# Final residual of the second block: from TensorE transposes into PSUM to a row-major copy made by VectorE block transposes and a DRAM round trip, added at the last evacuation

A Trainium2 kernel in raw Bass, reviewed for correctness before it was run.

## The reference

~~~python
import math
import jax, jax.numpy as jnp
from jax import lax
import numpy as np
D_MODEL = 2048
BATCH = 1
SEQ = 256
DEPTH = 1
MIX_WIDTH = D_MODEL
ATTN_WIDTH = MIX_WIDTH // 2
CONV_WIDTH = MIX_WIDTH - ATTN_WIDTH
N_HEADS = 8
HEAD_DIM = ATTN_WIDTH // N_HEADS
QK_DIM = HEAD_DIM // 2
CONV_K = 3
D_FF = ((8 * D_MODEL + 3 * 256 - 1) // (3 * 256)) * 256
N_BUCKETS = 32
MAX_DISTANCE = 128
Q_BLOCK = 128
NORM_EPS = 1e-6
SUBLN_EPS = 1e-5
IN_COLS = 3 * ATTN_WIDTH + 3 * CONV_WIDTH
def rms_norm(x, g, eps=NORM_EPS):
    xf = x.astype(jnp.float32)
    y = xf * lax.rsqrt(jnp.mean(xf * xf, axis=-1, keepdims=True) + eps)
    return (y * g.astype(jnp.float32)).astype(x.dtype)
def rel_bucket(dist):
    n = jnp.maximum(dist, 0)
    max_exact = N_BUCKETS // 2
    nf = jnp.maximum(n, max_exact).astype(jnp.float32)
    large = max_exact + (jnp.log(nf / max_exact) / math.log(MAX_DISTANCE / max_exact)
                         * (N_BUCKETS - max_exact)).astype(jnp.int32)
    large = jnp.minimum(large, N_BUCKETS - 1)
    return jnp.where(n < max_exact, n, large)
def diff_attention(q, k, v, lam, rel_bias):
    b, s = q.shape[0], q.shape[1]
    nb = s // Q_BLOCK
    scale = QK_DIM ** -0.5
    k_pos = jnp.arange(s, dtype=jnp.int32)
    q_blocks = q.reshape(b, nb, Q_BLOCK, N_HEADS, 2, QK_DIM).transpose(1, 0, 2, 3, 4, 5)
    starts = jnp.arange(nb, dtype=jnp.int32) * Q_BLOCK
    def block(args):
        q_blk, start = args
        q_pos = start + jnp.arange(Q_BLOCK, dtype=jnp.int32)
        dist = q_pos[:, None] - k_pos[None, :]
        bias = jnp.transpose(rel_bias[rel_bucket(dist)], (2, 0, 1)).astype(jnp.float32)
        logits = jnp.einsum('bqhcd,bkhcd->bhcqk', q_blk, k).astype(jnp.float32) * scale
        logits = logits + bias[None, :, None]
        logits = jnp.where(dist >= 0, logits, -jnp.inf)
        p = jax.nn.softmax(logits, axis=-1)
        w = (p[:, :, 0] - lam * p[:, :, 1]).astype(v.dtype)
        return jnp.einsum('bhqk,bkhe->bqhe', w, v)
    o = lax.map(block, (q_blocks, starts))
    return o.transpose(1, 0, 2, 3, 4).reshape(b, s, N_HEADS, HEAD_DIM)
def short_conv(h, w):
    return lax.conv_general_dilated(
        h, w[:, None, :].astype(h.dtype), window_strides=(1,),
        padding=[(CONV_K - 1, 0)], dimension_numbers=('NWC', 'WIO', 'NWC'),
        feature_group_count=h.shape[-1])
def first_inputs(seed: int = 0) -> dict:
    key = jax.random.key(seed)
    ks = jax.random.split(key, 20)
    f32 = jnp.float32
    nrm = lambda k, shape, s: jax.random.normal(k, shape, f32) * s
    gain = lambda k, shape: 1.0 + 0.05 * jax.random.normal(k, shape, f32)
    return {
        "x": jax.random.normal(ks[0], (BATCH, SEQ, D_MODEL), f32),
        "w_in": nrm(ks[1], (DEPTH, D_MODEL, IN_COLS), D_MODEL ** -0.5),
        "w_out": nrm(ks[2], (DEPTH, MIX_WIDTH, D_MODEL), MIX_WIDTH ** -0.5),
        "lambda_q1": nrm(ks[3], (DEPTH, QK_DIM), 0.1),
        "lambda_k1": nrm(ks[4], (DEPTH, QK_DIM), 0.1),
        "lambda_q2": nrm(ks[5], (DEPTH, QK_DIM), 0.1),
        "lambda_k2": nrm(ks[6], (DEPTH, QK_DIM), 0.1),
        "subln_gain": gain(ks[7], (DEPTH, HEAD_DIM)),
        "conv_w": nrm(ks[8], (DEPTH, CONV_K, CONV_WIDTH), CONV_K ** -0.5),
        "conv_norm_gain": gain(ks[9], (DEPTH, CONV_WIDTH)),
        "rel_bias": nrm(ks[10], (N_BUCKETS, N_HEADS), 0.5),
        "w_gate": nrm(ks[11], (DEPTH, D_MODEL, D_FF), D_MODEL ** -0.5),
        "w_up": nrm(ks[12], (DEPTH, D_MODEL, D_FF), D_MODEL ** -0.5),
        "w_down": nrm(ks[13], (DEPTH, D_FF, D_MODEL), D_FF ** -0.5),
        "norm_mix_pre": gain(ks[14], (DEPTH, D_MODEL)),
        "norm_mix_post": gain(ks[15], (DEPTH, D_MODEL)),
        "norm_ffn_pre": gain(ks[16], (DEPTH, D_MODEL)),
        "norm_ffn_post": gain(ks[17], (DEPTH, D_MODEL)),
    }
def first_block(x, w_in, w_out, lambda_q1, lambda_k1, lambda_q2, lambda_k2, subln_gain,
              conv_w, conv_norm_gain, rel_bias, w_gate, w_up, w_down,
              norm_mix_pre, norm_mix_post, norm_ffn_pre, norm_ffn_post):
    b, s, _ = x.shape
    A, C = ATTN_WIDTH, CONV_WIDTH
    split_at = [A, 2 * A, 3 * A, 3 * A + C, 3 * A + 2 * C]
    for l in range(DEPTH):
        lambda_init = 0.8 - 0.6 * math.exp(-0.3 * l)
        hn = rms_norm(x, norm_mix_pre[l])
        proj = hn @ w_in[l]
        q, k, v, gate_b, gate_c, hc = jnp.split(proj, split_at, axis=-1)
        q = q.reshape(b, s, N_HEADS, 2, QK_DIM)
        k = k.reshape(b, s, N_HEADS, 2, QK_DIM)
        v = v.reshape(b, s, N_HEADS, HEAD_DIM)
        lam = (jnp.exp(jnp.sum(lambda_q1[l].astype(jnp.float32) * lambda_k1[l].astype(jnp.float32)))
               - jnp.exp(jnp.sum(lambda_q2[l].astype(jnp.float32) * lambda_k2[l].astype(jnp.float32)))
               + lambda_init)
        a = diff_attention(q, k, v, lam, rel_bias)
        a = rms_norm(a, subln_gain[l], SUBLN_EPS) * (1.0 - lambda_init)
        a = a.reshape(b, s, A)
        c = gate_b * short_conv(gate_c * hc, conv_w[l])
        c = rms_norm(c, conv_norm_gain[l])
        mix = jnp.concatenate([a, c], axis=-1) @ w_out[l]
        x = x + rms_norm(mix, norm_mix_post[l])
        hn = rms_norm(x, norm_ffn_pre[l])
        f = (jax.nn.silu(hn @ w_gate[l]) * (hn @ w_up[l])) @ w_down[l]
        x = x + rms_norm(f, norm_ffn_post[l])
    return x
N_META = 16
HEAD_DIM_2 = 64
RWKV_HEADS = 16
RWKV_WIDTH = RWKV_HEADS * HEAD_DIM_2
FOX_HEADS = 16
FOX_WIDTH = FOX_HEADS * HEAD_DIM_2
DECAY_LORA = 96
AAA_LORA = 96
GATE_LORA = 256
D_FF_2 = -(-8 * D_MODEL // (3 * 256)) * 256
RMS_EPS = 1e-6
GN_EPS = 64e-5
ATTN_SCALE = HEAD_DIM_2 ** -0.5
RWKV_SPLITS = (RWKV_WIDTH, 2 * RWKV_WIDTH, 3 * RWKV_WIDTH,
               3 * RWKV_WIDTH + DECAY_LORA, 3 * RWKV_WIDTH + DECAY_LORA + AAA_LORA)
RWKV_COLS = 3 * RWKV_WIDTH + DECAY_LORA + AAA_LORA + GATE_LORA
FOX_SPLITS = (FOX_WIDTH, 2 * FOX_WIDTH, 3 * FOX_WIDTH)
FOX_COLS = 3 * FOX_WIDTH + FOX_HEADS
N_IN = RWKV_COLS + FOX_COLS + 2 * D_MODEL
F32 = jnp.float32
def _rms(x, g):
    xf = x.astype(F32)
    xf = xf * lax.rsqrt(jnp.mean(xf * xf, axis=-1, keepdims=True) + RMS_EPS)
    return xf.astype(x.dtype) * g
def _wkv7_scan(r, w, k, v, a, b):
    B, L, H, N = r.shape
    def step(S, inp):
        r_t, w_t, k_t, v_t, a_t, b_t = inp
        sa = jnp.einsum('bhvk,bhk->bhv', S, a_t)
        S = (S * w_t[:, :, None, :] + sa[..., None] * b_t[:, :, None, :]
             + v_t[..., None] * k_t[:, :, None, :])
        return S, jnp.einsum('bhvk,bhk->bhv', S, r_t)
    xs = tuple(jnp.swapaxes(t, 0, 1) for t in (r, w, k, v, a, b))
    _, y = lax.scan(step, jnp.zeros((B, H, N, N), F32), xs)
    return jnp.swapaxes(y, 0, 1)
def _rwkv7(z, w0, w2, a0, a2, g2, k_k, k_a, r_k, gn_w, gn_b):
    B, L, _ = z.shape
    r, k, v, wd, ad, gd = jnp.split(z, RWKV_SPLITS, axis=-1)
    w_log = -jax.nn.softplus(-(w0 + jnp.tanh(wd) @ w2).astype(F32)) - 0.5
    decay = jnp.exp(-jnp.exp(w_log))
    a = jax.nn.sigmoid((a0 + ad @ a2).astype(F32))
    g = jax.nn.sigmoid(gd) @ g2
    heads = lambda t: t.reshape(B, L, RWKV_HEADS, HEAD_DIM_2)
    kk = heads((k * k_k).astype(F32))
    kk = kk / jnp.maximum(jnp.sqrt(jnp.sum(kk * kk, axis=-1, keepdims=True)), 1e-12)
    kf = k.astype(F32) * (1.0 + (a - 1.0) * k_a.astype(F32))
    rh, kh, vh, ah, dh = heads(r.astype(F32)), heads(kf), heads(v.astype(F32)), heads(a), heads(decay)
    y = _wkv7_scan(rh, dh, kh, vh, -kk, kk * ah)
    mu = jnp.mean(y, axis=-1, keepdims=True)
    var = jnp.mean(jnp.square(y - mu), axis=-1, keepdims=True)
    y = (y - mu) * lax.rsqrt(var + GN_EPS)
    y = y * gn_w.astype(F32).reshape(RWKV_HEADS, HEAD_DIM_2) + gn_b.astype(F32).reshape(RWKV_HEADS, HEAD_DIM_2)
    y = y + jnp.sum(rh * kh * r_k.astype(F32), axis=-1, keepdims=True) * vh
    return y.reshape(B, L, RWKV_WIDTH).astype(z.dtype) * g
def _fox(z, q_g, k_g, f_bias):
    B, L, _ = z.shape
    q, k, v, fl = jnp.split(z, FOX_SPLITS, axis=-1)
    q = _rms(q.reshape(B, L, FOX_HEADS, HEAD_DIM_2), q_g)
    k = _rms(k.reshape(B, L, FOX_HEADS, HEAD_DIM_2), k_g)
    v = v.reshape(B, L, FOX_HEADS, HEAD_DIM_2)
    log_f = jax.nn.log_sigmoid(fl.astype(F32) + f_bias.astype(F32))
    c = jnp.swapaxes(jnp.cumsum(log_f, axis=1), 1, 2)
    bounds = [(0, N_META)] + [(s, min(s + Q_BLOCK, L)) for s in range(N_META, L, Q_BLOCK)]
    outs = []
    for s, e in bounds:
        sc = jnp.einsum('bqhd,bkhd->bhqk', q[:, s:e], k[:, :e]).astype(F32) * ATTN_SCALE
        sc = sc + c[:, :, s:e, None] - c[:, :, None, :e]
        causal = jnp.arange(s, e)[:, None] >= jnp.arange(e)[None, :]
        p = jax.nn.softmax(jnp.where(causal, sc, -jnp.inf), axis=-1)
        outs.append(jnp.einsum('bhqk,bkhd->bqhd', p.astype(v.dtype), v[:, :e]))
    return jnp.concatenate(outs, axis=1).reshape(B, L, FOX_WIDTH)
def _layer(h, n1, w_in, mu, w0, w2, a0, a2, g2, k_k, k_a, r_k, gn_w, gn_b,
           q_g, k_g, f_bias, w_a, w_b, w_o, n2, w_gu, w_dn):
    xn = _rms(h, n1)
    proj = xn @ w_in
    z_rwkv, z_fox, z_gate = jnp.split(proj, (RWKV_COLS, RWKV_COLS + FOX_COLS), axis=-1)
    z_prev = jnp.pad(z_rwkv, ((0, 0), (1, 0), (0, 0)))[:, :-1]
    z_rwkv = z_rwkv + (z_prev - z_rwkv) * mu
    y_a = _rwkv7(z_rwkv, w0, w2, a0, a2, g2, k_k, k_a, r_k, gn_w, gn_b)
    y_b = _fox(z_fox, q_g, k_g, f_bias)
    gates = jax.nn.sigmoid(z_gate.astype(F32)).astype(h.dtype)
    g_a, g_b = jnp.split(gates, 2, axis=-1)
    merged = g_a * (y_a @ w_a) + g_b * (y_b @ w_b)
    h = h + merged @ w_o
    gate, up = jnp.split(_rms(h, n2) @ w_gu, 2, axis=-1)
    return h + (jax.nn.silu(gate) * up) @ w_dn
def second_inputs(seed: int = 0) -> dict:
    key = jax.random.key(seed)
    ks = jax.random.split(key, 24)
    nrm = lambda k, shape, scale: jax.random.normal(k, shape, F32) * scale
    Dp = DEPTH
    return {
        'x': nrm(ks[0], (BATCH, SEQ, D_MODEL), 1.0),
        'meta_tokens': nrm(ks[1], (N_META, D_MODEL), 1.0),
        'norm1_g': 1.0 + nrm(ks[2], (Dp, D_MODEL), 0.05),
        'w_in': nrm(ks[3], (Dp, D_MODEL, N_IN), D_MODEL ** -0.5),
        'rwkv_mu': jax.random.uniform(ks[4], (Dp, RWKV_COLS), F32, 0.0, 1.0),
        'rwkv_w0': jax.random.uniform(ks[5], (Dp, RWKV_WIDTH), F32, -5.0, -1.0),
        'rwkv_w2': nrm(ks[6], (Dp, DECAY_LORA, RWKV_WIDTH), 0.5 * DECAY_LORA ** -0.5),
        'rwkv_a0': nrm(ks[7], (Dp, RWKV_WIDTH), 0.1),
        'rwkv_a2': nrm(ks[8], (Dp, AAA_LORA, RWKV_WIDTH), 0.5 * AAA_LORA ** -0.5),
        'rwkv_g2': nrm(ks[9], (Dp, GATE_LORA, RWKV_WIDTH), GATE_LORA ** -0.5),
        'rwkv_k_k': 0.85 + nrm(ks[10], (Dp, RWKV_WIDTH), 0.05),
        'rwkv_k_a': 1.0 + nrm(ks[11], (Dp, RWKV_WIDTH), 0.05),
        'rwkv_r_k': nrm(ks[12], (Dp, RWKV_HEADS, HEAD_DIM_2), 0.1),
        'rwkv_gn_w': 1.0 + nrm(ks[13], (Dp, RWKV_WIDTH), 0.05),
        'rwkv_gn_b': nrm(ks[14], (Dp, RWKV_WIDTH), 0.01),
        'fox_q_norm_g': 1.0 + nrm(ks[15], (Dp, HEAD_DIM_2), 0.05),
        'fox_k_norm_g': 1.0 + nrm(ks[16], (Dp, HEAD_DIM_2), 0.05),
        'fox_f_bias': jax.random.uniform(ks[17], (Dp, FOX_HEADS), F32, 1.0, 4.0),
        'w_branch_a': nrm(ks[18], (Dp, RWKV_WIDTH, D_MODEL), RWKV_WIDTH ** -0.5),
        'w_branch_b': nrm(ks[19], (Dp, FOX_WIDTH, D_MODEL), FOX_WIDTH ** -0.5),
        'w_o': nrm(ks[20], (Dp, D_MODEL, D_MODEL), D_MODEL ** -0.5),
        'norm2_g': 1.0 + nrm(ks[21], (Dp, D_MODEL), 0.05),
        'w_gate_up': nrm(ks[22], (Dp, D_MODEL, 2 * D_FF_2), D_MODEL ** -0.5),
        'w_down': nrm(ks[23], (Dp, D_FF_2, D_MODEL), D_FF_2 ** -0.5),
    }
def second_block(x, meta_tokens, norm1_g, w_in, rwkv_mu, rwkv_w0, rwkv_w2, rwkv_a0, rwkv_a2,
              rwkv_g2, rwkv_k_k, rwkv_k_a, rwkv_r_k, rwkv_gn_w, rwkv_gn_b, fox_q_norm_g,
              fox_k_norm_g, fox_f_bias, w_branch_a, w_branch_b, w_o, norm2_g, w_gate_up, w_down):
    B = x.shape[0]
    meta = jnp.broadcast_to(meta_tokens.astype(x.dtype)[None], (B, N_META, D_MODEL))
    h = jnp.concatenate([meta, x], axis=1)
    for l in range(DEPTH):
        h = _layer(h, norm1_g[l], w_in[l], rwkv_mu[l], rwkv_w0[l], rwkv_w2[l], rwkv_a0[l],
                   rwkv_a2[l], rwkv_g2[l], rwkv_k_k[l], rwkv_k_a[l], rwkv_r_k[l], rwkv_gn_w[l],
                   rwkv_gn_b[l], fox_q_norm_g[l], fox_k_norm_g[l], fox_f_bias[l], w_branch_a[l],
                   w_branch_b[l], w_o[l], norm2_g[l], w_gate_up[l], w_down[l])
    return h[:, N_META:]
def setup_inputs(seed=0):
    out = dict(first_inputs(seed))
    for name, value in second_inputs(seed + 1).items():
        if name != "x":
            out[name + "_2"] = value
    return out
def reference(
    x, w_in, w_out, lambda_q1, lambda_k1, lambda_q2, lambda_k2, subln_gain, conv_w,
    conv_norm_gain, rel_bias, w_gate, w_up, w_down, norm_mix_pre, norm_mix_post, norm_ffn_pre,
    norm_ffn_post, meta_tokens_2, norm1_g_2, w_in_2, rwkv_mu_2, rwkv_w0_2, rwkv_w2_2, rwkv_a0_2,
    rwkv_a2_2, rwkv_g2_2, rwkv_k_k_2, rwkv_k_a_2, rwkv_r_k_2, rwkv_gn_w_2, rwkv_gn_b_2,
    fox_q_norm_g_2, fox_k_norm_g_2, fox_f_bias_2, w_branch_a_2, w_branch_b_2, w_o_2, norm2_g_2,
    w_gate_up_2, w_down_2,
):
    x = first_block(
        x, w_in, w_out, lambda_q1, lambda_k1, lambda_q2, lambda_k2, subln_gain, conv_w,
        conv_norm_gain, rel_bias, w_gate, w_up, w_down, norm_mix_pre, norm_mix_post,
        norm_ffn_pre, norm_ffn_post,
    )
    return second_block(
        x, meta_tokens_2, norm1_g_2, w_in_2, rwkv_mu_2, rwkv_w0_2, rwkv_w2_2, rwkv_a0_2,
        rwkv_a2_2, rwkv_g2_2, rwkv_k_k_2, rwkv_k_a_2, rwkv_r_k_2, rwkv_gn_w_2, rwkv_gn_b_2,
        fox_q_norm_g_2, fox_k_norm_g_2, fox_f_bias_2, w_branch_a_2, w_branch_b_2, w_o_2,
        norm2_g_2, w_gate_up_2, w_down_2,
    )
_drawn_inputs = setup_inputs
def setup_inputs(seed=0):
    import zlib
    import numpy as np
    out = dict(_drawn_inputs(seed))
    spreads = {}
    factors = {'lambda_q1': 3.548,
     'lambda_q2': 56.63,
     'norm1_g_2': 2.999,
     'rwkv_w2_2': 8.0,
     'rwkv_a0_2': 7.363,
     'rwkv_k_k_2': 64.0,
     'rwkv_k_a_2': 5.288,
     'rwkv_gn_w_2': 30.381,
     'rwkv_gn_b_2': 64.0,
     'fox_q_norm_g_2': 8.0,
     'fox_k_norm_g_2': 8.0,
     'norm2_g_2': 8.0}
    for name, (base, spread) in spreads.items():
        noise = np.random.default_rng([zlib.crc32(name.encode()), seed]).standard_normal(out[name].shape)
        drawn = base * np.exp(spread * noise) if base else spread * noise
        out[name] = __import__('jax').numpy.asarray(drawn.astype(out[name].dtype))
    for name, factor in factors.items():
        out[name] = (out[name] * factor).astype(out[name].dtype)
    return out
~~~

## The kernel before

This version passed the check below.

Parts that the change does not touch are left out, as marked.

~~~python
import itertools
import math
from contextlib import ExitStack
import numpy as np
import concourse.bass as bass
from concourse import mybir
P = 128
D = 2048
SEQ = 256
META = 16
TOK = META + SEQ
KT = D // P
FF = 5632
FT = FF // P
HEADS = 8
HD = 128
QK = 64
CONV_K = 3
BUCKETS = 32
MAX_DIST = 128
CT = 1024 // P
LANES = 16
RHD = 64
LORA = 96
BLOCK = 32
RWKV_COLS = 3 * 1024 + 2 * LORA + 256
FOX0 = RWKV_COLS
GATE0 = RWKV_COLS + 3 * 1024 + LANES
UNIT_K = 4
UNIT_C = 512
SIDE_BANK = 6
RAW = 4
LAMBDA_INIT = 0.2
ARENA = 19500
MASKED = -1e30
DECAY_SCALE = -math.exp(-0.5)
RMS_EPS = 1e-6
SUBLN_EPS = 1e-5
GN_EPS = 64e-5
F32 = mybir.dt.float32
F32R = mybir.dt.float32r
ALU = mybir.AluOpType
ACT = mybir.ActivationFunctionType
AX = mybir.AxisListType.X
def constants():
# ... lines 46 to 84 left out
    parts["line_mask"] = np.tile(np.where(dist >= 0, 0.0, MASKED), (P, 1))
# ... lines 86 to 111 left out
def transformer_pair_kernel(nc, a, out, table_at):
    ctx = ExitStack()
    with ctx:
        sb = lambda name, shape, dt=F32: ctx.enter_context(nc.sbuf_tensor(name, shape, dt))
        sem = lambda name: ctx.enter_context(nc.semaphore(name))
# ... lines 117 to 124 left out
        T = {n: tab[:, b:e] for n, (b, e) in table_at.items() if e <= n_tab}
# ... lines 126 to 140 left out
        psum = ctx.enter_context(nc.psum_tensor("psum", [P, 8, 512], F32))
# ... lines 142 to 149 left out
        line_dram = nc.dram_tensor("bias_lines", [HEADS, P, SEQ + P], F32, kind="Internal").ap()
# ... lines 151 to 163 left out
        G_PRE, G_POST, G_FPRE, G_FPOST, G_CONV, W_CONV, G_SUBLN = 0, 16, 32, 48, 64, 72, 96
# ... lines 165 to 170 left out
        X = slice(META, TOK)
# ... lines 172 to 190 left out
        W_OUT_K = (0, 4, 8, 12)
        CONV_BLOCKS = [4096 + P * n for n in range(16)] + [3072 + P * n for n in range(8)]
# ... lines 193 to 261 left out
        def unit_hi(lin, i, s, halves=range(2)):
# ... lines 263 to 268 left out
            for h in halves:
                nc.scalar.activation(w_hi[:, s % 2, 2 * h:2 * h + 2, 0:wd],
                                     w_raw[:, s % RAW, 2 * h:2 * h + 2, 0:wd],
                                     ACT.Copy).then_inc(hi_ready, 1)
        def unit_lo(lin, i, s, halves=range(2)):
            n, wd = len(lin.units), lin.width
            u = lin.u0 + n * i + s
            for h in halves:
                nc.vector.wait_ge(hi_ready, 2 * u + h + 1)
                nc.vector.tensor_tensor(w_lo[:, s % 2, 2 * h:2 * h + 2, 0:wd],
                                        w_raw[:, s % RAW, 2 * h:2 * h + 2, 0:wd],
                                        w_hi[:, s % 2, 2 * h:2 * h + 2, 0:wd].bitcast(F32),
                                        ALU.subtract).then_inc(lo_ready, 1)
        def products(dst, w1, w0, k, tok, first, last, wide=False):
            pe, n = nc.tensor, tok.stop - tok.start
            if wide:
# ... lines 285 to 331 left out
        def wait_tile(lin, i, g, m):
# ... lines 333 to 335 left out
            else:
                nc.vector.wait_ge(acc_done, lin.d0 + lin.tiles // 4 * 3 * i + 3 * g + m + 1)
        def table(f):
            n = next(tables_in)
            nc.scalar.activation(unused[:, n:n + 1], lam[:, 7:8], f)
        def run_hooks(hooks, i, s):
            if isinstance(i, int):
                for f in list(hooks.get((i, s), ())) + list(hooks.get(s, ()) if i == 0 else ()):
                    f()
        def stream_act(lin, hooks={}, after_unit={}, made=0):
            def body(i):
                for s in range(len(lin.units)):
# ... lines 348 to 353 left out
            repeat(nc.scalar, lin.iters, body, lin.unrolled)
        def stream_dve(lin, evac, hooks={}, made=0, ahead=None, apart=()):
            n, groups = len(lin.units), lin.tiles // 4
            size = n // groups
# ... lines 358 to 372 left out
            evac(lin.iters - 1, groups - 1)
        def stream_pe(lin, tok, hooks={}, widths=(P,) * 4, ks=None, made=0, bank_wait={}, by_k=None,
                      mid={}):
            n, groups = len(lin.units), lin.tiles // 4
# ... lines 377 to 401 left out
        R_TOK = slice(META - 2, TOK)
# ... lines 403 to 424 left out
        def quarter_ready(even, odd, lin, u, n):
            if n % 2:
                return odd, 2 * u + n // 2 + 1
            return even, 2 * side_count(lin, u) + n // 2 + 1
        def side_hi(first, lin, u, n):
            if n == 0:
                nc.scalar.wait_ge(raw_ready[u % RAW], 16 * (u // RAW + 1))
# ... lines 432 to 435 left out
            nc.scalar.activation(side_view(w_hi, u % 2, 4 * n, 4), side_view(w_raw, u % RAW, 4 * n, 4),
                                 ACT.Copy).then_inc(hi_ready if n % 2 else side_hi_ready, 1)
        def side_lo(lin, u, n):
            nc.vector.wait_ge(*quarter_ready(side_hi_ready, hi_ready, lin, u, n))
# ... lines 440 to 521 left out
        def down_act(lin, act_base):
            def body(i, slot):
# ... lines 524 to 529 left out
                nc.scalar.activation(act_hi[:, 4 * slot:4 * slot + 4, X], hid[:, bass.ds(4 * i, 4), :],
                                     ACT.Copy).then_inc(act_hi_ready, 1)
                for s in range(4):
                    unit_hi(lin, i, s)
# ... lines 534 to 542 left out
            return lambda: down_lo(lin, act_base, 0, 0)
        def down_dve(lin, act_base, last=lambda s: None):
            def body(i, slot):
                if not isinstance(i, int) or i > 0:
                    down_lo(lin, act_base, i, slot)
                for s in range(1, 4):
                    unit_lo(lin, i, s)
                    if isinstance(i, int) and i == lin.iters - 1:
                        last(s)
            down_steps(nc.vector, lin.iters, body)
        def down_out(m):
            return psum[:, m // 2, (m % 2) * SEQ:(m % 2 + 1) * SEQ]
        def down_pe(lin, lo_base, before_last=lambda s: None):
            def body(i, slot):
                nc.tensor.wait_ge(act_lo_ready, lo_base + i + 1)
                first = isinstance(i, int) and i == 0
                last = isinstance(i, int) and i == lin.iters - 1
                for s in range(4):
                    if first and s < 2:
                        nc.tensor.wait_ge(acc_free, lin.t0 - 2 + 2 * s)
                    if last:
                        before_last(s)
                    tiles = [(down_out(4 * s + m), m * P, P, None) for m in range(4)]
                    unit_mm(lin, i, s, tiles, 4 * slot, X, first, last, [True, False] * 2)
            down_steps(nc.tensor, lin.iters, body)
        def rows_pe(lin, lo_base):
            pe = nc.tensor
            def residual(s):
                for b in range(2):
                    for j in range(4):
                        pe.matmul(psum[:, 2 * s + b, j * P:(j + 1) * P],
                                  res[:, 4 * s + j, META + b * P:META + (b + 1) * P], ident,
                                  start=j == 0, stop=False, skip_group_check=True)
            def body(i, slot):
                pe.wait_ge(act_lo_ready, lo_base + i + 1)
                first = isinstance(i, int) and i == 0
                last = isinstance(i, int) and i == lin.iters - 1
                for s in range(4):
                    u = lin.u0 + 4 * i + s
                    if first:
                        if s < 2:
                            pe.wait_ge(acc_free, lin.t0 - 2 + 2 * s)
                        residual(s)
                    pe.wait_ge(lo_ready, 2 * u + 2)
                    for b in range(2):
                        out_rows = psum[:, 2 * s + b, :]
                        half = slice(META + b * P, META + (b + 1) * P)
                        for k in range(UNIT_K):
                            w1, w0 = w_hi[:, s % 2, k], w_lo[:, s % 2, k]
                            x1, x0 = act_hi[:, 4 * slot + k, half], act_lo[:, 4 * slot + k, half]
                            pe.matmul(out_rows, x1, w1, start=False, stop=False, skip_group_check=True)
                            pe.matmul(out_rows, x1, w0, start=False, stop=False, skip_group_check=True)
                            mm = pe.matmul(out_rows, x0, w1, start=False, stop=last and k == UNIT_K - 1,
                                           skip_group_check=True)
                        if b == 1:
                            mm.then_inc(unit_used, 1)
                        elif last:
                            mm.then_inc(rows_done, 1)
            down_steps(pe, lin.iters, body)
        hid = area(0, FT, SEQ)
        gate_n = area(FT * SEQ, 4, SEQ)
        gate_s = area(FT * SEQ + 4 * SEQ, 4, SEQ)
        up_n = area(FT * SEQ + 8 * SEQ, 4, SEQ)
        silu_done = sem("silu_done")
        hid_done = sem("hid_done")
        def hid_ready(lin):
            return hid_done, (L["ffn"].iters if lin is L["down"] else 2 * L["ffn"].iters)
        def take_tiles(lin, i, g, dst, op1=None):
            for m in range(4):
                wait_tile(lin, i, g, m)
                nc.vector.tensor_tensor(dst(m), psum[:, first_bank(lin, i, g) + m, 0:SEQ], rstd[:, X],
                                        ALU.mult).then_inc(acc_free, 1)
        scaled = sem("scaled")
        def add_halves(lin, i, g, dst):
            for m in range(4):
                wait_tile(lin, i, g, m)
                nc.vector.tensor_reduce(dst(m), psum[:, first_bank(lin, i, g) + m]
                                        .rearrange("p (h n) -> p n h", h=2), AX, ALU.add) \
                    .then_inc(acc_free, 1)
        def ffn_evac(lin, q):
            n = lin.iters * q
            by_token = rstd[:, X].unsqueeze(1).broadcast_to([P, 4, SEQ])
            def evac(i, g):
                part = up_n if g else gate_n
                add_halves(lin, i, g, lambda m: part[:, m])
                nc.vector.wait_ge(acc_free, lin.t0 + 8 * i + 4 * g + 4)
                nc.vector.tensor_tensor(part, part, by_token, ALU.mult) \
                    .then_inc(scaled, 1)
                if g == 1:
# ... lines 632 to 636 left out
        def ffn_silu(lin, q):
            def silu(i):
                nc.scalar.wait_ge(scaled, 2 * (lin.iters * q + i) + 1)
                nc.scalar.activation(gate_s, gate_n, ACT.Silu).then_inc(silu_done, 1)
            return {6: silu}
        SQ = area(14400, KT, TOK)
        sq_done, sums_done, mean_done, var_done, inv_done, rstd_done = (
            sem(n) for n in ("sq_done", "sums_done", "mean_done", "var_done", "inv_done", "rstd_done"))
        NORM = {n: q for q, n in enumerate(("pre", "fpre", "n1", "n2"))}
        sum_sq = sb("sum_sq", [P, TOK])
        def norm_inv(name, tok, bank=4):
# ... lines 648 to 654 left out
            return f
        def norm_rstd(name, tok):
            def f():
                nc.scalar.wait_ge(inv_done, NORM[name] + 1)
# ... lines 659 to 665 left out
        PREV = {"ffn": "w_out", "w_o": "branch", "ffn2": "w_o"}
# ... lines 667 to 707 left out
        POST_BANK, NORM_BANK = (4, 0), 3
# ... lines 709 to 712 left out
        class GroupNorm:
# ... lines 714 to 716 left out
            def group_square(self, g):
                nc.scalar.activation(self.squares[:, 4 * g:4 * g + 4, 0:self.tok.stop - self.tok.start],
                                     res[:, 4 * g:4 * g + 4, self.tok], ACT.Square).then_inc(group_sq, 1)
            def group_part(self, g):
                n, v = self.tok.stop - self.tok.start, nc.vector
                v.wait_ge(group_sq, 4 * self.nth + g + 1)
# ... lines 723 to 733 left out
        class Post(GroupNorm):
# ... lines 735 to 742 left out
            def by_gain(self, g):
                for k in range(4 * g, 4 * g + 4):
                    ins = nc.scalar.activation(f_gain[:, k], f_out[:, k], ACT.Copy, scale=self.gain(k))
                ins.then_inc(post_gain, 1)
            def square_last(self):
                for k in range(12, KT):
                    nc.scalar.wait_ge(acc_free, self.t0 + k + 1)
                    nc.scalar.activation(f_sq[:, k], f_out[:, k], ACT.Square).then_inc(post_sq, 1)
            def part(self, g):
                v, n = nc.vector, 2 * self.q + g + 1
                v.wait_ge(post_sq, 7 * self.q + g + 1)
# ... lines 754 to 850 left out
        ROWS = ([("norm_mix_pre", 0, G_PRE), ("norm_mix_post", 0, G_POST), ("norm_ffn_pre", 0, G_FPRE),
# ... lines 852 to 915 left out
        def start_pe_x(g):
# ... lines 917 to 931 left out
            if g == 0:
                pe.wait_ge(s_rows[0], 16 * ROWS0)
                pe.transpose(psum[:, 0, 0:P], rows_in[:, 0], ident).then_inc(*start_pe.did("vec0"))
        def start_pe_vec1():
            pe = nc.tensor
            pe.wait_ge(s_tab, 16)
            pe.wait_ge(s_rows[1], 16 * ROWS1)
            pe.wait_ge(*start_dve.after(("x", 14)))
            pe.transpose(psum[:, 6, 0:P], rows_in[:, 1], ident).then_inc(*start_pe.did("vec1"))
        def start_pe_lines(n):
            pe = nc.tensor
# ... lines 943 to 976 left out
        def start_dve_x(g):
            v = nc.vector
            for k in (4 * g, 4 * g + 2):
                v.wait_ge(*start_pe.after(("x", k)))
                v.tensor_copy(res[:, k], psum[:, 4 + k % 4, 0:TOK]).then_inc(*start_dve.did(("x", k)))
            if g == 0:
                v.wait_ge(*start_pe.after("vec0"))
# ... lines 984 to 1018 left out
        H = HEADS
# ... lines 1020 to 1044 left out
        CONV_DST = [gc_t, hc_t, gb_t]
        n_side_conv = L["conv"].iters
        def mixer_pe(side):
# ... lines 1048 to 1057 left out
            for i in range(H + 1):
# ... lines 1059 to 1072 left out
                if i > 0:
# ... lines 1074 to 1089 left out
                    pe.matmul(o[:, P:SEQ], v_tok[:, 1, hc], ws[:, SEQ:SEQ + P], start=False,
                              stop=True, skip_group_check=True).then_inc(*at_pe.did(("o", h)))
                    side(6)
            pe.wait_ge(*at_act.after(("osq", H - 1)))
# ... lines 1094 to 1116 left out
        def mixer_act(side):
            s = nc.scalar
            side(4)
            for n in range(4):
                s.wait_ge(*at_pe.after(("v", n)))
                s.activation(v_tok[:, n // 2, (n % 2) * 512:(n % 2 + 1) * 512], psum[:, n, :],
                             ACT.Copy).then_inc(*at_act.did(("v", n)))
            side(2)
            for i in range(H + 1):
# ... lines 1126 to 1163 left out
            def c_hi(j):
                s.wait_ge(*at_dve.after(("c", j)))
                s.activation(act_hi[:, CT + j, X], hc_t[:, j], ACT.Copy).then_inc(act_hi_ready, 1)
            for n in range(3):
                csq(n)
            unit_hi(L["w_out"], 0, 0)
            for j in range(CT):
                s.wait_ge(*at_dve.after(("a", j)))
                if j % 4 == 0:
                    s.wait_ge(side_used, 3 * n_side_conv - 2 + j // 4)
                s.activation(act_hi[:, j, X], v_t[:, j], ACT.Copy).then_inc(act_hi_ready, 1)
            csq(3)
            unit_hi(L["w_out"], 0, 1)
# ... lines 1177 to 1352 left out
        ALL = slice(0, TOK)
        PIECES = [slice(0, META), slice(META, META + P), slice(META + P, TOK)]
# ... lines 1355 to 1363 left out
        ZP = TOK + 1
# ... lines 1365 to 1371 left out
        PAIR = 64
# ... lines 1373 to 1380 left out
        RUN = META + 2 * P + 3
# ... lines 1382 to 1409 left out
        INV_DVE = ["raw1", "n8", "n8t", "i8t", "ip2", "p2t", "nm", "nm_diag", "ip4", "s8t", "s16t",
                   "gram", "s32t", "gm0", "v64", "x64t", "v128", "x128"]
        INV_ACT = ["raw0", "p2", "r1t", "s8", "v16", "s16", "v32", "s32", "x64", "v128", "x128"]
# ... lines 1413 to 1427 left out
        PE_INV = ["p2", "r1t", "p4", "gram0", "s8", "v16", "gram1", "s16", "v32", "s32", "v64", "x64t", "x64",
# ... lines 1429 to 1437 left out
        fox_dram = nc.dram_tensor("fox_rows", [24, P, TOK], F32, kind="Internal").ap()
# ... lines 1439 to 1494 left out
        PRO_SLOTS, STEP_SLOTS = 20, 31
# ... lines 1496 to 1755 left out
        def rwkv_act(side):
# ... lines 1757 to 1781 left out
            for j in range(8):
                PEA = lambda n: rp.after((n, j))
# ... lines 1784 to 1808 left out
                for h in range(2):
                    ins = s.activation(tokm[mh[h]].rearrange("p a b -> p (a b)"),
                                       psum[mh[h], 2, 0:3 * RHD], ACT.Copy)
                ins.then_inc(*ra.did(("toks", j)))
                side(6)
                def copy(dst, src):
# ... lines 1815 to 1834 left out
                for b in (1, 3, 0, 2):
                    ins = copy(inv_t[rows32(b), :, cols32(b)], blocks_of(4, 4)[rows32(b)])
                ins.then_inc(*ra.did(("s32", j)))
                side(1)
                s.wait_ge(*PEA("x64"))
                for b in (2, 0):
                    ins = copy(inv_t[rows32(b), :, cols32(b + 1)], blocks_of(1, 4)[rows32(b)])
                ins.then_inc(*ra.did(("x64", j)))
                side(1)
                s.wait_ge(*PEA(("v128", 1)))
# ... lines 1845 to 1871 left out
        def rwkv_dve(side):
# ... lines 1873 to 1896 left out
            for j in range(8):
                R_, K_, V_ = zt(j), zt(8 + j), zt(16 + j)
                D_ = lambda n: rd.did((n, j))
                A_ = lambda n: rd.after((n, j))
# ... lines 1901 to 1942 left out
                PEA = lambda n: rp.after((n, j))
                TT = v.tensor_tensor
# ... lines 1945 to 1984 left out
                for h in range(2):
                    ins = TT(gm0[mh[h], 0, mh[h]], raw[mh[h], 5, 0:META], mask[mh[h], mh[h]], ALU.mult)
                ins.then_inc(*D_("gm0"))
                side(1)
                v.wait_ge(*PEA("v64"))
# ... lines 1990 to 1993 left out
                v.wait_ge(*PEA("x64t"))
                v.tensor_copy(inv64[rows32(1), :, 0:BLOCK], blocks_of(0, 4)[rows32(1)]).then_inc(*D_("x64t"))
                gram_mask(1, 1)
                side(1)
# ... lines 1998 to 2072 left out
        FOX_AT = ARENA - 24 * TOK
        fox_all = area(FOX_AT, 24, TOK)
        fq, fk, fv = (fox_all[:, 8 * n:8 * n + 8] for n in range(3))
        V_ROWS = 16 * ZP
# ... lines 2077 to 2089 left out
        C_ROW = (RHD, 0)
# ... lines 2091 to 2130 left out
        def fox_dve(side):
# ... lines 2132 to 2149 left out
            for t, h in ((qn[0], 1), (kn[0], 1), (qn[1], 0), (kn[1], 0)):
                ins = v.memset(t[h * RHD:(h + 1) * RHD], 0.0)
            ins.then_inc(*fd.did("zeros"))
            v.wait_ge(*fd.after("zeros"))
            v.memset(qn[0][C_ROW[0]:C_ROW[0] + 1], 1.0)
# ... lines 2155 to 2158 left out
            for j in range(9):
                D_ = lambda n: fd.did((n, j))
# ... lines 2161 to 2172 left out
                if j > 0:
# ... lines 2174 to 2177 left out
                    for h in range(2):
                        for b, part in enumerate((fs[:, h, 0:N1], fs[:, h, N1:])):
                            ins = v.tensor_scalar(part, part, frs[:, 2 * h + b:2 * h + b + 1], None,
                                                  ALU.mult)
                    ins.then_inc(*fd.did(("w", j - 1)))
                    if j < 8:
                        side(3)
# ... lines 2185 to 2227 left out
        def fox_act(side):
# ... lines 2229 to 2237 left out
            def exps(j):
                fs, fmx, fsum = fs_s[j % 2], fmx_s[:, j % 2], fsum_s[:, j % 2]
                s.wait_ge(*fd.after(("neg", j)))
                for h in range(2):
                    for b, part in enumerate((fs[:, h, 0:N1], fs[:, h, N1:])):
                        n = 2 * h + b
                        ins = s.activation(part, part, ACT.Exp, bias=fmx[:, n:n + 1],
                                           accum_out=fsum[:, n:n + 1])
                ins.then_inc(*fa.did(("exp", j)))
            def values(j):
                s.wait_ge(*fp.after(("v", j)))
# ... lines 2249 to 2251 left out
            def weights(j):
                s.wait_ge(*fp.after(("wt", j)))
                s.activation(fwt, psum[:, 0:2, 0:384], ACT.Copy)
                s.activation(fwm[0:META], psum[0:META, 3, :].rearrange("p (h t) -> p h t", h=2),
                             ACT.Copy).then_inc(*fa.did(("wt", j)))
            def outs(j):
                s.wait_ge(*fp.after(("o", j)))
                s.activation(fq[:, j, X], psum[:, 2, 0:SEQ], ACT.Copy).then_inc(*fa.did(("o", j)))
            for j in range(8):
                side(4)
# ... lines 2262 to 2291 left out
        def fox_pe(side):
# ... lines 2293 to 2329 left out
            for j in range(9):
# ... lines 2331 to 2378 left out
                for h, r in enumerate(hs):
                    mm = pe.matmul(psum[r, 2, P:SEQ], vt[:, 1, r], fwt[:, h, 256:384], start=False,
                                   stop=True, skip_group_check=True)
                mm.then_inc(*fp.did(("o", j - 1)))
                if j < 7:
# ... lines 2384 to 2388 left out
        FOX_LAST = 2
# ... lines 2390 to 2396 left out
        gate_order = ([(0, n) for n in range(6)] + [(2, 0), (2, 3), (0, 6), (0, 7), (2, 1), (2, 2)]
                      + [(1, n) for n in range(6)] + [(3, n) for n in range(14)])
        gate_tiles = [gate_parts[part][:, n:n + 1] for part, n in gate_order]
        assert len(gate_tiles) == 32 and 28 * ZP + 14 * SEQ <= after_gm
        merged = area(FOX_AT + 8 * TOK, KT, SEQ)
# ... lines 2402 to 2416 left out
        def gates_sigmoid(n):
            nc.scalar.wait_ge(acc_free, L["gates"].t0 + 18 if n < 2 else L["gates"].t1)
            for part in (gate_parts[1:2], gate_parts[0:3:2], gate_parts[3:])[n]:
                ins = nc.scalar.activation(part, part, ACT.Sigmoid)
            if n > 0:
                ins.then_inc(gates_done, 1)
        def branch_evac(i, g):
            lin, v = L["branch"], nc.vector
            if isinstance(i, int) and i == 0:
                v.wait_ge(gates_done, g + 1)
            for m in range(4):
                wait_tile(lin, i, g, m)
                n = 4 * i + m
                dst = merged[:, n:n + 1] if g == 0 else gated[:, m:m + 1]
                b = first_bank(lin, i, g) + m
                v.tensor_tensor(dst, psum[:, b:b + 1, 0:SEQ], gate_tiles[KT * g + 4 * i + m], ALU.mult) \
                    .then_inc(acc_free, 1)
            if g == 1:
                v.wait_ge(acc_free, lin.t0 + 8 * i + 8)
                part = merged[:, 4 * i:4 * i + 4]
                v.tensor_tensor(part, part, gated, ALU.add).then_inc(merged_done, 1)
        def add_evac(i, g):
            lin, v = L["w_o"], nc.vector
            for m in range(4):
                wait_tile(lin, i, g, m)
                t, b = res[:, bass.ds(4 * i + m, 1), X], first_bank(lin, i, g) + m
                v.tensor_tensor(t, psum[:, b:b + 1, 0:SEQ], t, ALU.add).then_inc(acc_free, 1)
        y_out = area(0, 2, D)
        rows_done, end_cp, stored = sem("rows_done"), [sem("end_act"), sem("end_dve")], sem("stored")
        def end_copy(g, b):
            dst, src = y_out[:, b, g * 512:(g + 1) * 512], psum[:, 2 * g + b, :]
            if b:
                nc.vector.wait_ge(unit_used, L["down2"].u1 - 3 + g)
                nc.vector.tensor_copy(dst, src).then_inc(end_cp[1], 1)
            else:
                nc.scalar.wait_ge(rows_done, g + 1)
                nc.scalar.activation(dst, src, ACT.Copy).then_inc(end_cp[0], 1)
        def end_sp():
            for g in range(4):
                c = slice(512 * g, 512 * g + 512)
                for b in range(2):
                    nc.sync.wait_ge(end_cp[b], g + 1)
                    nc.sync.dma_start(out[0, b * P:(b + 1) * P, c], y_out[:, b, c]).then_inc(stored, 16)
            nc.sync.wait_ge(stored, 128)
        PRE_BANK = 7
        pre = GroupNorm(0, X, bank=PRE_BANK)
        LAST_MEAN = 3
        last_norm = GroupNorm(3, X, area(6144, KT, SEQ), area(6144 + KT * SEQ, 4, SEQ), LAST_MEAN)
        def last_square(g):
            nc.scalar.wait_ge(acc_free, L["w_o"].t0 + 4 * g + 4)
            last_norm.group_square(g)
        posts = [Post(0, L["w_out"], lambda k: va(G_POST + k), "ffn", lambda k: va(G_FPRE + k), X, "fpre"),
                 Post(1, L["down"], lambda k: va(G_FPOST + k), *BLOCK2_IN, "n1")]
        block = ctx.enter_context(nc.Block())
        @block.sync
        def _(sp):
            start_sp()
            start_sp_late()
            stream_sp_first(L["w_in"])
            side_sp(L["conv"])
            stream_sp(L["w_out"])
            stream_sp(L["ffn"])
            down_sp(L["down"])
            stream_sp(L["rkv"])
# ... lines 2481 to 2483 left out
            stream_sp(L["w_o"])
            stream_sp(L["ffn2"])
            down_sp(L["down2"])
            end_sp()
        @block.tensor
        def _(pe):
# ... lines 2490 to 2515 left out
            fox_pe(side)
            stream_pe(L["branch"], X, parts_wait("branch"), ks=[0, 4, 8, 12], made=2)
            stream_pe(L["w_o"], X, parts_wait("w_o"))
            stream_pe(L["ffn2"], X, both(parts_wait("ffn2"), {4: [last_norm.group_mean]}),
                      bank_wait={(0, 4): {LAST_MEAN: (var_done, NORM["n2"] + 1)}})
            rows_pe(L["down2"], LO_BASE["down2"])
        @block.scalar
        def _(act):
            rows_load(act, 0)
            start_act_x(0)
            stream_act(L["w_in"], {1: [lambda: start_act_x(1)],
# ... lines 2527 to 2529 left out
                                   4: [lambda: pre.group_square(2), lambda: pre.group_square(3)],
                                   (1, 2): [norm_rstd("pre", X), start_act_lambda]}, made=1)
            mixer_act(ready_beside(side_act(L["conv"])))
            p = posts[0]
            stream_act(L["w_out"], both({(g + 1, 1): [lambda g=g: p.square(g)] for g in range(3)},
                                        {(g + 1, 2): [lambda g=g: p.by_gain(g)] for g in range(3)}), made=3)
            unit_hi(L["ffn"], 0, 0)
            p.act_first()
            stream_act(L["ffn"], p.act_hooks(6), ffn_silu(L["ffn"], 0), made=2)
            down_act(L["down"], ACT_BASE["down"])
            p = posts[1]
            table(ACT.Sqrt)
            p.square(0)
            p.by_gain(0)
            p.square(1)
            unit_hi(L["rkv"], 0, 0)
            p.by_gain(1)
            p.square(2)
            p.by_gain(2)
            p.act_first()
            stream_act(L["rkv"], both(p.act_hooks((1, 2)), all_lerps(shifted, 2)), made=2)
            stream_act(L["lora"], lerps(shifted, 6, 2))
            side = ready_beside(side_act(L["fox"], L["gates"]))
            rwkv_act(side)
            fox_act(side)
            stream_act(L["branch"], {3: [lambda: gates_sigmoid(1)], 4: [lambda: gates_sigmoid(2)]}, made=2)
            table(ACT.Sqrt)
            unit_hi(L["w_o"], 0, 0)
            for k in range(KT):
                if k == 8:
                    unit_hi(L["w_o"], 0, 1)
                act.wait_ge(merged_done, k // 4 + 1)
                part_hi("w_o", merged[:, k], k, X)
            stream_act(L["w_o"], {(g + 1, 3): [lambda g=g: last_square(g)] for g in range(3)}, made=2)
            unit_hi(L["ffn2"], 0, 0)
            for k in range(KT):
                if k == 8:
                    unit_hi(L["ffn2"], 0, 1)
                if k % 4 == 0:
                    act.wait_ge(acc_free, L["w_o"].t0 + k + 4)
                part_hi("ffn2", res[:, k, X], k, X, vb(G_N2 + k))
            stream_act(L["ffn2"], {2: [lambda: last_square(3)],
                                     6: [norm_rstd("n2", X), lambda: table(ACT.Silu)]},
                       ffn_silu(L["ffn2"], 1), made=2)
            down_act(L["down2"], ACT_BASE["down2"])
            for g in range(4):
                end_copy(g, 0)
        @block.vector
        def _(v):
            start_dve_clear()
            start_dve_x(0)
            lin, sides = L["w_in"], []
            def to_proj(i, g):
                if isinstance(i, int) and i == 0:
                    unit_lo(lin, 1, 1)
                    start_dve_vec1()
                    norm_inv("pre", X, PRE_BANK)()
                    v.wait_ge(rstd_done, NORM["pre"] + 1)
                take_tiles(lin, i, g, lambda m: proj[:, bass.ds(4 * i + m, 1), :])
            stream_dve(lin, to_proj, both(
                {1: [lambda: start_dve_x(1)],
                 2: [lambda: pre.group_part(0), lambda: start_dve_x(2), lambda: pre.group_part(1)],
                 3: [lambda: start_dve_x(3)],
                 4: [lambda: pre.group_part(2), lambda: pre.group_part(3)]},
                {at: [lambda n=n: start_dve_lines(n)] for n, at in enumerate(((2, 2), (2, 3), (2, 4), (3, 1)))}),
                       made=1, apart=[(1, 1)],
                       ahead=lambda: sides.append(ready_beside(side_dve((L["conv"], conv_evac)))))
            mixer_dve(sides[0])
            p = posts[0]
            stream_dve(L["w_out"], lambda i, g: copy_tiles(
                L["w_out"], i, g, lambda m: f_out[:, 4 * i + m]),
                {(g + 1, 2): [lambda g=g: p.part(g)] for g in range(2)}, made=3,
                ahead=lambda: unit_lo(L["ffn"], 0, 0))
            evac = ffn_evac(L["ffn"], 0)
            def ffn_take(i, g):
# ... lines 2605 to 2607 left out
                evac(i, g)
            stream_dve(L["ffn"], ffn_take, p.dve_hooks(), made=1, apart=[(0, 5)],
                       ahead=down_ahead(L["down"], ACT_BASE["down"]))
            p = posts[1]
# ... lines 2612 to 2614 left out
            down_dve(L["down"], ACT_BASE["down"], last_step)
            p.part(0)
            down_copy(L["down"], 2)
            p.part(1)
            unit_lo(L["rkv"], 0, 0)
            down_copy(L["down"], 3)
            def to_z(first, widths=(P,) * 4):
                def evac(i, g):
                    if first == 0 and isinstance(i, int) and i == 0:
                        unit_lo(L["rkv"], 1, 1)
                        posts[1].norm_inv()
                    lin = L["lora" if first else "rkv"]
                    tok = R_TOK if r_tiles(lin, i) else ALL
                    take(lin, i, g, lambda m: z[:, bass.ds(first + 4 * i + m, 1), 1 + tok.start:ZP], tok, widths)
                return evac
            stream_dve(L["rkv"], to_z(0), both(p.dve_hooks(), {(1, 0): [lerp_ready]}, all_lerps(lerp, 3)), made=1, apart=[(1, 1)],
                       ahead=lambda: unit_lo(L["lora"], 0, 0))
            stream_dve(L["lora"], to_z(24, lora_w), lerps(lerp, 6, 3), made=1,
                       ahead=lambda: sides.append(ready_beside(side_dve((L["fox"], fox_evac),
                                                                        (L["gates"], gates_evac)))))
# ... lines 2635 to 2637 left out
            unit_lo(L["branch"], 0, 1)
            for k in range(8, KT):
                part_lo("branch", y_src(k), k, X)
            def parts_of_w_o():
                unit_lo(L["w_o"], 0, 0)
                for k in range(8):
                    part_lo("w_o", merged[:, k], k, X)
            stream_dve(L["branch"], branch_evac, made=2, ahead=parts_of_w_o)
            unit_lo(L["w_o"], 0, 1)
            for k in range(8, KT):
                part_lo("w_o", merged[:, k], k, X)
            def parts_of_ffn2():
                unit_lo(L["ffn2"], 0, 0)
                for k in range(8):
                    part_lo("ffn2", res[:, k, X], k, X, vb(G_N2 + k))
            stream_dve(L["w_o"], add_evac, {(g + 1, 3): [lambda g=g: last_norm.group_part(g)] for g in range(3)},
                       made=2, ahead=parts_of_ffn2)
            unit_lo(L["ffn2"], 0, 1)
            for k in range(8, KT):
                part_lo("ffn2", res[:, k, X], k, X, vb(G_N2 + k))
            evac2 = ffn_evac(L["ffn2"], 1)
            def ffn2_take(i, g):
                if isinstance(i, int) and i == 0 and g == 0:
                    unit_lo(L["ffn2"], 0, 5)
                    norm_inv("n2", X, LAST_MEAN)()
                    v.wait_ge(rstd_done, NORM["n2"] + 1)
                evac2(i, g)
            stream_dve(L["ffn2"], ffn2_take, {2: [lambda: last_norm.group_part(3)]}, made=2, apart=[(0, 5)],
                       ahead=down_ahead(L["down2"], ACT_BASE["down2"]))
            def last_step2(s):
                if s > 1:
                    end_copy(s - 2, 1)
            down_dve(L["down2"], ACT_BASE["down2"], last_step2)
            end_copy(2, 1)
            end_copy(3, 1)
        @block.gpsimd
        def _(pool):
            rows_load(pool, 1)
            mixer_pool()
            rwkv_pool()
            fox_pool()
_TABLES, _AT = constants()
_INS = ["x", "w_in", "w_out", "lambda_q1", "lambda_k1", "lambda_q2", "lambda_k2", "subln_gain",
        "conv_w", "conv_norm_gain", "rel_bias", "w_gate", "w_up", "w_down", "norm_mix_pre",
        "norm_mix_post", "norm_ffn_pre", "norm_ffn_post", "meta_tokens_2", "norm1_g_2", "w_in_2",
        "rwkv_mu_2", "rwkv_w0_2", "rwkv_w2_2", "rwkv_a0_2", "rwkv_a2_2", "rwkv_g2_2", "rwkv_k_k_2",
        "rwkv_k_a_2", "rwkv_r_k_2", "rwkv_gn_w_2", "rwkv_gn_b_2", "fox_q_norm_g_2", "fox_k_norm_g_2",
        "fox_f_bias_2", "w_branch_a_2", "w_branch_b_2", "w_o_2", "norm2_g_2", "w_gate_up_2",
        "w_down_2"]
def kernel(**inputs):
    import numpy as _np
    import concourse.bacc as _bacc
    from concourse import mybir as _mybir
    from concourse.bass_utils import run_bass_kernel_spmd as _run
    nc = _bacc.Bacc("TRN2", target_bir_lowering=False, num_devices=1)
    n_tab = max(e for n, (b, e) in _AT.items() if n not in ("bucket_hot", "line_mask"))
    arrays = {name: _np.ascontiguousarray(inputs[name]) for name in _INS}
    arrays["tables"] = _np.ascontiguousarray(_TABLES[:, :n_tab])
    arrays["line_tables"] = _np.ascontiguousarray(_TABLES[:, n_tab:])
    a = {name: nc.dram_tensor(name, v.shape, _mybir.dt.from_np(v.dtype), kind="ExternalInput").ap()
         for name, v in arrays.items()}
    out = nc.dram_tensor("out", (1, SEQ, D), _mybir.dt.float32, kind="ExternalOutput").ap()
# ... lines 2700 to 2702 left out
~~~

## The change

The last down projection accumulates in token-major rows, while the residual `res` is feature-major. The earlier version used TensorE to place the transposed residual in PSUM before the products. This version takes that work off TensorE: during `ffn2`, VectorE transposes `res` in 32x32 blocks, four DMAs scatter the blocks to rows in DRAM, and one DMA loads the rows into `y_out`. VectorE then adds PSUM to `y_out` in place at the end, and the first product of each bank starts the accumulation.

~~~diff
--- before.py
+++ after.py
@@ -566,14 +566,8 @@
                     unit_mm(lin, i, s, tiles, 4 * slot, X, first, last, [True, False] * 2)
             down_steps(nc.tensor, lin.iters, body)
         def rows_pe(lin, lo_base):
             pe = nc.tensor
-            def residual(s):
-                for b in range(2):
-                    for j in range(4):
-                        pe.matmul(psum[:, 2 * s + b, j * P:(j + 1) * P],
-                                  res[:, 4 * s + j, META + b * P:META + (b + 1) * P], ident,
-                                  start=j == 0, stop=False, skip_group_check=True)
             def body(i, slot):
                 pe.wait_ge(act_lo_ready, lo_base + i + 1)
                 first = isinstance(i, int) and i == 0
                 last = isinstance(i, int) and i == lin.iters - 1
@@ -581,17 +575,17 @@
                     u = lin.u0 + 4 * i + s
                     if first:
                         if s < 2:
                             pe.wait_ge(acc_free, lin.t0 - 2 + 2 * s)
-                        residual(s)
                     pe.wait_ge(lo_ready, 2 * u + 2)
                     for b in range(2):
                         out_rows = psum[:, 2 * s + b, :]
                         half = slice(META + b * P, META + (b + 1) * P)
                         for k in range(UNIT_K):
                             w1, w0 = w_hi[:, s % 2, k], w_lo[:, s % 2, k]
                             x1, x0 = act_hi[:, 4 * slot + k, half], act_lo[:, 4 * slot + k, half]
-                            pe.matmul(out_rows, x1, w1, start=False, stop=False, skip_group_check=True)
+                            pe.matmul(out_rows, x1, w1, start=first and k == 0, stop=False,
+                                      skip_group_check=True)
                             pe.matmul(out_rows, x1, w0, start=False, stop=False, skip_group_check=True)
                             mm = pe.matmul(out_rows, x0, w1, start=False, stop=last and k == UNIT_K - 1,
                                            skip_group_check=True)
                         if b == 1:
@@ -2440,18 +2434,34 @@
             for m in range(4):
                 wait_tile(lin, i, g, m)
                 t, b = res[:, bass.ds(4 * i + m, 1), X], first_bank(lin, i, g) + m
                 v.tensor_tensor(t, psum[:, b:b + 1, 0:SEQ], t, ALU.add).then_inc(acc_free, 1)
-        y_out = area(0, 2, D)
-        rows_done, end_cp, stored = sem("rows_done"), [sem("end_act"), sem("end_dve")], sem("stored")
+        y_out = area(14400, 2, D)
+        res_blocks = area(14400, KT, SEQ)
+        rows_done, end_cp, stored = sem("rows_done"), [sem("end_rows0"), sem("end_rows1")], sem("stored")
+        res_dram = nc.dram_tensor("residual_rows", [SEQ, D], F32, kind="Internal").ap()
+        blocks_done, blocks_out, res_rows_in = sem("blocks_done"), sem("blocks_out"), sem("res_rows_in")
+        def block_turn(g):
+            c = slice(4 * g, 4 * g + 4)
+            for k in range(4 * g, 4 * g + 4):
+                ins = nc.vector.transpose(res_blocks[:, k], res[:, k, X])
+            ins.then_inc(blocks_done, 1)
+        def blocks_store():
+            nc.scalar.wait_ge(blocks_done, 4)
+            rows_at = res_dram.rearrange("(c i) (k a j) -> a i k c j", i=BLOCK, k=KT, j=BLOCK)
+            for q in range(4):
+                part = res_blocks[BLOCK * q:BLOCK * (q + 1)].rearrange("p k (c j) -> p k c j", j=BLOCK)
+                nc.scalar.dma_start(rows_at[q], part).then_inc(blocks_out, 16)
+        def rows_load_back():
+            nc.scalar.wait_ge(blocks_out, 16 * 4)
+            nc.scalar.dma_start(y_out, res_dram.rearrange("(b p) d -> p b d", p=P)).then_inc(res_rows_in, 16)
         def end_copy(g, b):
             dst, src = y_out[:, b, g * 512:(g + 1) * 512], psum[:, 2 * g + b, :]
             if b:
                 nc.vector.wait_ge(unit_used, L["down2"].u1 - 3 + g)
-                nc.vector.tensor_copy(dst, src).then_inc(end_cp[1], 1)
             else:
-                nc.scalar.wait_ge(rows_done, g + 1)
-                nc.scalar.activation(dst, src, ACT.Copy).then_inc(end_cp[0], 1)
+                nc.vector.wait_ge(rows_done, g + 1)
+            nc.vector.tensor_tensor(dst, src, dst, ALU.add).then_inc(end_cp[b], 1)
         def end_sp():
             for g in range(4):
                 c = slice(512 * g, 512 * g + 512)
                 for b in range(2):
@@ -2568,13 +2578,13 @@
                 if k % 4 == 0:
                     act.wait_ge(acc_free, L["w_o"].t0 + k + 4)
                 part_hi("ffn2", res[:, k, X], k, X, vb(G_N2 + k))
             stream_act(L["ffn2"], {2: [lambda: last_square(3)],
-                                     6: [norm_rstd("n2", X), lambda: table(ACT.Silu)]},
+                                     6: [norm_rstd("n2", X), lambda: table(ACT.Silu)],
+                                     8: [blocks_store]},
                        ffn_silu(L["ffn2"], 1), made=2)
+            rows_load_back()
             down_act(L["down2"], ACT_BASE["down2"])
-            for g in range(4):
-                end_copy(g, 0)
         @block.vector
         def _(v):
             start_dve_clear()
             start_dve_x(0)
@@ -2661,16 +2671,23 @@
                     unit_lo(L["ffn2"], 0, 5)
                     norm_inv("n2", X, LAST_MEAN)()
                     v.wait_ge(rstd_done, NORM["n2"] + 1)
                 evac2(i, g)
-            stream_dve(L["ffn2"], ffn2_take, {2: [lambda: last_norm.group_part(3)]}, made=2, apart=[(0, 5)],
+            stream_dve(L["ffn2"], ffn2_take, {2: [lambda: last_norm.group_part(3)],
+                                              6: [lambda: block_turn(0), lambda: block_turn(1)],
+                                              7: [lambda: block_turn(2), lambda: block_turn(3)]},
+                       made=2, apart=[(0, 5)],
                        ahead=down_ahead(L["down2"], ACT_BASE["down2"]))
             def last_step2(s):
+                if s == 2:
+                    v.wait_ge(res_rows_in, 16)
                 if s > 1:
+                    end_copy(s - 2, 0)
                     end_copy(s - 2, 1)
             down_dve(L["down2"], ACT_BASE["down2"], last_step2)
-            end_copy(2, 1)
-            end_copy(3, 1)
+            for g in (2, 3):
+                end_copy(g, 0)
+                end_copy(g, 1)
         @block.gpsimd
         def _(pool):
             rows_load(pool, 1)
             mixer_pool()
~~~

## The check

The check is the build for the chip, then a run in the instruction-level simulator with its race detector on. The run must end, and the outputs must be finite and agree with the reference within bounds. The ways it can end:

A. it passes
B. a data race: two accesses to the same memory (SBUF, PSUM or DRAM) that nothing orders, a PSUM bank conflict among them
C. a semaphore race: a wait that different increments can meet, or an increment or clear that is not ordered with a wait and can change what the wait sees
D. deadlock or hang: instructions wait on each other for ever, whether the build finds the cycle, the simulator stops, or the run times out
E. NaN or inf turns up in an output or on the way
F. wrong values: finite, but they differ from the reference by more than the check allows
G. a read of memory that was never written or still holds another tile's data, or an access out of bounds
H. the build refuses the kernel: no space, an operand or instruction that the hardware rules do not allow, or a check of the builder such as low-precision accumulation
I. the chip stops the program with an error

## The review, before the run

**Layout.** By the Trainium skill's VectorE page, a VectorE transpose handles each 32x32 block on its own. So `res_blocks[32q+i, k, 32c+j]` holds `res[32q+j, k, token 32c+i]`, which is feature 128k+32q+j. `rows_at` uses `"(c i) (k a j) -> a i k c j"` with c=8, i=32, k=16, a=4, j=32. `rows_at[q][i,k,c,j]` is therefore row 32c+i, column 128k+32q+j, the same element. The four stores cover all 256x2048 words, so the load reads nothing unwritten. `"(b p) d -> p b d"` matches `y_out[:, b, c]` and the output rows.

**Arena.** `hid` ends at 11264 and `up_n` at 14336. `res_blocks` and `y_out` both take 14400 to 18496, below 19500. The last norm sits at 6144 to 11264. `merged` (15148 to 19244) overlaps, but its ACT and VectorE readers finish before the `w_o` products that VectorE has already evacuated. `y_out` no longer overlaps `hid`, which matters because it is now loaded before `down_act` reads `hid`.

**Order of the round trip.**
- `res` is written by `add_evac` on VectorE. ACT waits `acc_free` before `part_hi("ffn2", ...)`, and VectorE's own `part_lo` up to k=15 follows that, so the transposes read finished data.
- The transposes increment `blocks_done` once per group, four in all, against `wait_ge(blocks_done, 4)`.
- The stores add 4x16 to `blocks_out`. `rows_load_back` waits for 64, which orders both the DRAM read and the overwrite of `res_blocks` by `y_out`. Waiting on completion is what the skill's DMA page requires for such a dependent pair.
- VectorE waits `res_rows_in` at 16 before the first `end_copy`.

**Hooks and deadlock.** `ffn2` has eight units per trip, so ACT's key 8 works only if the stream runs hooks after its last unit. `branch` settles this: `ks=[0, 4, 8, 12]` gives it four units, and its key 4 holds `gates_sigmoid(2)`, without which `wait_ge(gates_done, g + 1)` could not pass for g=1. At key 8 ACT has already issued `unit_hi(0,7)`. VectorE reaches its key 7 needing units only up to (0,6), the squares that ACT makes at key 2 and the rstd that ACT makes at key 6. No cycle appears.

**PSUM.** `start=first and k == 0` falls on the first product of each bank `2*s+b`. Each output covers the full 512 columns and 128 partitions, one group per bank. The skill's PSUM page says that such a first matmul clears the bits of its bank, so the old contents do not enter. The `acc_free` waits still precede the first write. For a dynamic `i`, `first` is False.

**Tail.** Bank 2g waits `rows_done >= g+1`; bank 2g+1 waits `unit_used >= u1-3+g`. At s=2 VectorE waits only for unit 0 of the last trip, and at s=3 for unit 1, whose lo parts are made. Each `end_cp[b]` reaches 4 and `end_sp` waits g+1 on both. The add takes one PSUM and one SBUF input.

**Interleaved DRAM writes.** The four stores write interleaved 128-byte runs without order among themselves, but to disjoint bytes. The existing `out` stores also interleave columns and passed.

**Numerics.** The residual is moved unchanged and added in fp32 after the products instead of before, a rounding-level difference.

**Least trusted place.** `nc.scalar.dma_start(rows_at[q], part)`. The DRAM side has steps i=2048, k=128, c=65536, j=1. Here i and k merge into 512 steps of 128, which leaves three dimensions. A shape common to this and the SBUF side's 32 partitions, however, would be 32x16x8x32. If the builder needs one shape for both sides, a builder limit there would refuse the kernel. The innermost run is contiguous, and 4096 runs per DMA is far below the descriptor limit.

Chances: A 0.62, B 0.05, C 0.01, D 0.05, E 0.01, F 0.05, G 0.02, H 0.18, I 0.01.

Forecast: A

## The result

The version passed the check. It also gave the right result on a Trainium2 chip.

## Which parts matter

Each of these was run through the same check:

- the change without its part at lines 593 to 593 (from `pe.matmul(out_rows, x1, w1, start=False, stop=False, skip_group_check=`) of the kernel before: gave wrong values ("output 0 (1, 256, 2048): relative error 1.780e+00 (under 2e-2 is asked for); farthest at (0, 174, 1106): 642.3668212890625 for 25.43305015563965")
- the change without its part at lines 2450 to 2453 (from `nc.vector.tensor_copy(dst, src).then_inc(end_cp[1], 1)`) of the kernel before: deadlocked ("DeadlockException: Deadlock detected! / simulate(): machine quiescent with 5 timeline(s) still parked — deadlock: /   core 0 I-22920: parked on SemWait { wait: SyncWait { sync_type: semaphore, id: 97, ant_name: Some("barrier_Pool_Activation_PE_DVE_SP_release"), wait_mode: sem_ge_imm, wait_value: Some(1), wait_reg: None }, receive_overhead_ns: 4 }")

## Why

**Layout of the round trip.** A block transpose puts `res[32q+j, k, token 32c+i]` at `res_blocks[32q+i, k, 32c+j]`. The rearrange `"(c i) (k a j) -> a i k c j"` sends that word to row 32c+i, column 128k+32q+j, which is its own token and feature. The four stores cover 4 x 32 x 16 x 8 x 32 = 524288 words, exactly 256 x 2048, so the load back reads nothing unwritten. Swapping `c` and `i`, or `a` and `k`, inside the parentheses on the left would keep every size legal in the rearrange and map the words to other rows or columns. That was not run.

**Counts.** `run_hooks` takes a plain key only `if i == 0`, so VectorE's keys 6 and 7 call `block_turn` four times. That meets `nc.scalar.wait_ge(blocks_done, 4)`. Four stores add 64 for `nc.scalar.wait_ge(blocks_out, 16 * 4)`. If ACT's key 8 had never been called, `blocks_out` would stay at 0 and that wait could not pass. The run ended, so the hook runs.

**One address, two tiles.** `res_blocks` and `y_out` both start at 14400. The wait for all four stores keeps the load from overwriting blocks still being read, and also orders the DRAM read after the DRAM writes. Waiting for 48 could leave one or more of the stores unfinished, since all four count on one semaphore. That was not run.

**Why `y_out` moved.** The load is issued before `down_act`, which reads `hid` at 0 to 11264. At the old address 0 the 4096 words would have landed inside `hid`. At 14400 they sit above `up_n`, which ends at 14336. The old address was not run.

**First matmul of each bank.** Formerly the residual products opened each bank with `start=j == 0`. With them gone, `start=first and k == 0` must do so. One run decides this: with the old `start=False` in its place the output was finite but wrong, with relative error 1.780e+00. The farthest element, row 174 and column 1106, lies in b=1, g=2, bank 5. This fits earlier contents of the bank being added to the sum. The Trainium skill's PSUM page states the rule: a matmul without the first flag adds wherever an earlier matmul left the written bit set.

**The last step.** VectorE's `v.wait_ge(res_rows_in, 16)` precedes its first `end_copy`. Bank 2g waits `rows_done`, which the last trip raises once per s. Bank 2g+1 waits `unit_used` at u1-3+g, which the last trip's unit g satisfies. In `down_dve`, `unit_lo` for s=2 and s=3 comes before `last(s)`, and the copies called there wait only for units 0 and 1. Unit 3's lo part stands behind the copies made at s=2, but these need only unit 0 from PE, so no cycle forms. Each `end_cp[b]` reaches 4 for the waits in `end_sp`.

**The second left-out run.** It kept the old lines of `end_copy`, so b=0 was again an ACT wait and copy, but called from the `@block.vector` function. It deadlocked. The message names a wait for the release of an all-engine barrier, not the wait that holds it up. By count no cycle arises: if those instructions stood after `down_act` on ACT, `rows_done` would release them. The likely cause is that ACT instructions emitted in VectorE's function never reach ACT's stream. `end_cp[0]` would then stay at 0, and `nc.sync.wait_ge(end_cp[b], g + 1)` in `end_sp` would wait before SP could reach the barrier. The message does not confirm this.

**Not settled.** The hook placement in `stream_act` and `stream_dve` and the waits in `part_lo` are left out above. The order of the `res` writes before the transposes is printed in part: `last_norm.group_part(3)` at VectorE's key 2 waits on `group_sq`, which ACT raises for g=3 after waiting for `acc_free` at `w_o`'s t0 + 16. That key 2 runs before key 6 rests on the left-out lines and the clean run.

## On a chip

A simulator pass alone leaves open whether the DRAM round trip keeps its order under real DMA timing; the Trainium skill's DMA page says dependent DMAs are ordered only by the full completion count, which this code waits for. The reported Trainium2 run gave the right result, though one run does not cover every timing.

## The review in hindsight

The forecast of A was right. The steps that decided it were the index map through `rows_at`, the arena addresses, the 64-count wait before `y_out` overwrites `res_blocks`, and the check that `start=first and k == 0` falls on the first product of each bank. The run with `start=False` confirms that the last of these carries the result.

The 0.18 kept for a build refusal rested on matching both sides of the DMA in one shape, 32x16x8x32; the build took the DMA, whose DRAM side merges to three dimensions. Two steps were thinner than they read. "a VectorE transpose handles each 32x32 block on its own" was applied to fp32 tiles, while the figures on that page are for bf16, so the dtype was assumed. And "VectorE's own `part_lo` up to k=15 follows that" gives program order, since the waits in `part_lo` are not printed; a printed completion wait was there to cite, the one on `group_sq` in `group_part(3)` at VectorE's key 2.

The review did not mention that moving the b=0 wait and copy to `nc.vector` is needed once `end_copy(g, 0)` is called from VectorE's function. The change does this correctly, so nothing was missed in the outcome.

## What to carry to other kernels

When the instruction that opened a PSUM accumulation is removed, check that the new first matmul of every bank carries the start flag; here the omission gave finite, wrong values and no other sign. When a call moves from one engine's function to another's, check that the instructions inside it move to the same engine; the mixed form deadlocked here. In a DRAM round trip, whether or not it reuses its source bytes as the destination, require a wait for the full count of all stores before the load.
